# A change to a kernel

A Trainium2 kernel in raw Bass for eight cores. Each change is traced through the code before it is run; then its result is given, and at the end why.

## The inputs

From the reference program:

~~~python
D_MODEL = 1024
BATCH = 1
SEQ = 1024
DEPTH = 1
CHUNK = 64
Q_BLOCK = 2 * CHUNK
D_MIX = D_MODEL
D_CONV = D_MIX // 4
D_POOL = D_MIX // 4
D_ATTN = D_MIX // 2
N_HEADS = 8
HEAD_DIM = D_ATTN // N_HEADS
CONV_K = 31
POOL_WINDOWS = (2, 4, 8, 16)
N_POOL_GROUPS = len(POOL_WINDOWS)
POOL_GROUP = D_POOL // N_POOL_GROUPS
D_FF = ((8 * D_MODEL // 3 + 127) // 128) * 128
FFN_CONV_K = 3
D_IN = 2 * D_CONV + D_POOL + 3 * D_ATTN
EPS = 1e-6
kernel_name = "hybrid_conv_pool_stickbreak_block"
_drawn_inputs = setup_inputs
def setup_inputs(seed: int = 0) -> dict:
    key = jax.random.key(seed)
    ks = jax.random.split(key, 20)
    f32 = jnp.float32
    nrm = lambda k, shape, s: jax.random.normal(k, shape, f32) * s
    return {
        "x": jax.random.normal(ks[0], (BATCH, SEQ, D_MODEL), f32),
        "norm1_g": 1.0 + nrm(ks[1], (DEPTH, D_MODEL), 0.05),
        "w_in": nrm(ks[2], (DEPTH, D_MODEL, D_IN), D_MODEL ** -0.5),
        "conv_dw_w": nrm(ks[3], (DEPTH, CONV_K, D_CONV), CONV_K ** -0.5),
        "conv_dw_b": nrm(ks[4], (DEPTH, D_CONV), 0.02),
        "conv_ln_g": 1.0 + nrm(ks[5], (DEPTH, D_CONV), 0.05),
        "conv_ln_b": nrm(ks[6], (DEPTH, D_CONV), 0.02),
        "conv_pw_w": nrm(ks[7], (DEPTH, D_CONV, D_CONV), D_CONV ** -0.5),
        "conv_pw_b": nrm(ks[8], (DEPTH, D_CONV), 0.02),
        "pool_w": nrm(ks[9], (DEPTH, N_POOL_GROUPS, POOL_GROUP, POOL_GROUP), POOL_GROUP ** -0.5),
        "pool_scale": 1.0 + nrm(ks[10], (DEPTH, D_POOL), 0.1),
        "w_out": nrm(ks[11], (DEPTH, D_MIX, D_MODEL), D_MIX ** -0.5),
        "norm2_g": 1.0 + nrm(ks[12], (DEPTH, D_MODEL), 0.05),
        "ffn_up": nrm(ks[13], (DEPTH, D_MODEL, 2 * D_FF), D_MODEL ** -0.5),
        "ffn_dw_w": nrm(ks[14], (DEPTH, FFN_CONV_K, D_FF), FFN_CONV_K ** -0.5),
        "ffn_dw_b": nrm(ks[15], (DEPTH, D_FF), 0.02),
        "ffn_down": nrm(ks[16], (DEPTH, D_FF, D_MODEL), D_FF ** -0.5),
        "final_g": 1.0 + nrm(ks[17], (D_MODEL,), 0.05),
    }
def setup_inputs(seed=0):
    import zlib
    import numpy as np
    out = dict(_drawn_inputs(seed))
    spreads = {}
    factors = {'conv_dw_b': 5.548,
     'conv_ln_g': 3.306,
     'conv_ln_b': 8.0,
     'conv_pw_b': 6.597,
     'ffn_dw_b': 5.833}
    for name, (base, spread) in spreads.items():
        noise = np.random.default_rng([zlib.crc32(name.encode()), seed]).standard_normal(out[name].shape)
        drawn = base * np.exp(spread * noise) if base else spread * noise
        out[name] = __import__('jax').numpy.asarray(drawn.astype(out[name].dtype))
    for name, factor in factors.items():
        out[name] = (out[name] * factor).astype(out[name].dtype)
    return out
~~~

## The kernel

This version passes the check below. Parts that the changes do not touch are left out, as marked.

~~~python
from contextlib import ExitStack
from itertools import islice
import concourse.bass as bass
from concourse import mybir
F32 = mybir.dt.float32
F32R = mybir.dt.float32r
BF16 = mybir.dt.bfloat16
ALU = mybir.AluOpType
ACT = mybir.ActivationFunctionType
P = 128
CORES = 8
S = 1024
D = 1024
KT = D // P
TT = S // P
BANK = 512
HEADS = 8
PAIRS = HEADS // 2
DH = 64
D_ATTN = HEADS * DH
CONV_K = 31
POOL_WINDOWS = (2, 4, 8, 16)
D_CONV = 256
D_FF = 2816
FT = D_FF // P
GRP = 4
NG = -(-FT // GRP)
DOWN_V = 3
FFN_K = 3
HALO = FFN_K - 1
EXT = P + HALO
TAIL = EXT + CONV_K - 1
PTAIL = EXT + max(POOL_WINDOWS) - 1
HROWS = 32
HKEYS = S - P
EPS = 1e-6
MASK = -float(2 ** 17)
SCALE = DH ** -0.5
VEC = {}
_at = 0
for _name, _n in (("conv_w", 2 * CONV_K), ("conv_b", 2), ("ln_g", 2), ("ln_b", 2),
                  ("pw_b", 2), ("pool_scale", 2), ("ffn_w", FFN_K * FT), ("ffn_b", FT), ("halo_keep", 1),
                  ("inv_count", 2 * EXT)):
    VEC[_name] = _at
    _at += _n
NVEC = _at
OWN_GATE, OWN_A, OWN_POOL, OWN_Q, NOWN = 0, 2, 4, 6, 10
OWN_SLOTS = 6
WARM_STEPS = 14
W_RING = 3
W_SLOTS = W_RING + 2
ROW_STEP = 3
ROW_OWN, ROW_BANK = 2, 2
X_SLOTS = 6
HT = TT // 2
JOBS = ["V0", "V1", "V2", "V3", "V4", "V5", "V6", "V7", "AV0", "PW0", "AV1", "PW1", "AV2", "AV3"]
JOB = {name: n for n, name in enumerate(JOBS)}
SIDE = ("POOL0", "LN_SUM", "POOL1", "LN_VAR")
SIDE_BANK0 = 2
JOB_BANK0 = 4
MIX_JOB = ["PW0", "PW1", "POOL0", "POOL1", "AV0", "AV1", "AV2", "AV3"]
MIX_ORDER = (2, 3, 4, 0, 5, 1, 6, 7)
EARLY = 2
def group_tiles(g):
    return list(range(GRP * g, min(GRP * (g + 1), FT)))
def build(nc, io):
    out = io["out"]
    with ExitStack() as ctx:
        def sem(name):
            return ctx.enter_context(nc.semaphore(name))
        def sb(where, name, shape, dt=F32):
            return where.enter_context(nc.sbuf_tensor(name, shape, dt))
        psum = ctx.enter_context(nc.psum_tensor("psum", [P, 8, BANK], F32))
        bank = [psum[:, b, :] for b in range(8)]
# ... lines 75 to 81 left out
        ones = sb(ctx, "ones", [P, P])
        eps = sb(ctx, "eps", [P, 1])
        with ExitStack() as w:
            rstd_row = sb(w, "rstd_row", [P, S])
# ... lines 86 to 88 left out
        mixT = sb(ctx, "mixT", [P, KT, EXT])
# ... lines 90 to 142 left out
            wout = sb(w, "wout", [P, KT, D])
# ... lines 144 to 163 left out
        with ExitStack() as w:
# ... lines 165 to 171 left out
            inner = sb(w, "inner", [P, GRP, P])
        aT = sb(ctx, "aT", [P, HEADS, TT, EXT])
        w_raw = sb(ctx, "w_raw", [P, W_RING, D_ATTN])
        x1sq = xog
        down_raw = [down_raw_a[:, 0, :], down_raw_a[:, 1, :], down_raw_b[:, 0, :], down_raw_b[:, 1, :]]
        names = """x_high x_low w_high w_low k_step k_ready k_read k_high k_low q_high q_low
            squared var_ready root_ready rstd_ready ones_rounded diag_ready row_ready row_read ones_set own_scaled own_ready own_read sig_done u_done halo_set conv_ready
            pool_mean job_ready z_ready z_read stick_done tr_ready tr_read at_zero
            ln_centred ln_squared ln_scaled ln_affine swish_done
            x1_ready x1_added x1g_done x1_squared sum2_set x1_high x1_low sum2_ready var2_ready root2_ready rstd2_ready
            col_ready col_set gate_ready gate_read taps_done gelu_done val_high val_low val_ready val_scaled
            valT_ready inner_done inner_high inner_low down_high down_low_v down_low_p down_done
            y_ready fin_squared fin_part fg_halved y_gained fin_root fin_rstd act_step dve_step pool_step""".split()
        s = {n: sem(n) for n in names}
        job_read = [sem(f"job_read{b}") for b in range(2)]
        side_ready = {name: sem(f"side_ready_{name}") for name in SIDE}
        side_read = {name: sem(f"side_read_{name}") for name in SIDE}
        y_done = [sem(f"y_done{h}") for h in range(2)]
        dma = {}
        for name, slots in (("vecs", 1), ("consts", 1), ("gains", 1), ("small", 2), ("x", X_SLOTS),
                            ("wk", KT), ("wv", W_SLOTS), ("xn", TT), ("own", OWN_SLOTS), ("wout", KT),
                            ("gate", TT), ("val", 2), ("down", 4), ("xo", 1), ("fg", 1), ("y", 2)):
            dma[name] = [sem(f"{name}_loaded{n}") for n in range(slots)]
        def vcol(name, n=0, k=1):
            return vecs[:, VEC[name] + n:VEC[name] + n + k]
        class Own:
            def __init__(self, eng, name):
                self.eng, self.sem, self.n = eng, s[name], 0
            def mark(self, ins):
                ins.then_inc(self.sem, 1)
                self.n += 1
            def wait(self):
                self.eng.wait_ge(self.sem, self.n)
            def done(self, ins):
                self.mark(ins)
                self.wait()
        def weight_rows(k):
            if k < KT:
                return wk_raw[:, k, :]
            slot = (k - KT) % W_SLOTS
            return w_raw[:, slot, :] if slot < W_RING else (w_raw_b, w_raw_c)[slot - W_RING][:]
        def wait_weights(eng, k):
            if k < KT:
                eng.wait_ge(dma["wk"][k], 16)
            else:
                eng.wait_ge(dma["wv"][(k - KT) % W_SLOTS], 16 * ((k - KT) // W_SLOTS + 1))
        def token_rows(t):
            return (xn_a, xn_b)[t // HT][:, t % HT, :]
        def wait_job_read(eng, name):
            n = JOB[name]
            if n >= 2:
                eng.wait_ge(job_read[n % 2], n // 2)
        def wait_job_read_out(eng, name):
            eng.wait_ge(job_read[JOB[name] % 2], JOB[name] // 2 + 1)
        def job_bank(name):
            return bank[JOB_BANK0 + JOB[name] % 2]
        def side_bank(name):
            return bank[SIDE_BANK0 + SIDE.index(name) % 2][:, 0:EXT]
        def wait_side_bank(eng, name):
            n = SIDE.index(name)
            if n >= 2:
                eng.wait_ge(side_read[SIDE[n - 2]], 1)
            else:
                eng.wait_ge(s["z_read"], HEADS)
        def wait_down_low(eng, f):
            g, n = divmod(f, GRP)
            if n < DOWN_V:
                eng.wait_ge(s["down_low_v"], DOWN_V * g + n + 1)
            else:
                eng.wait_ge(s["down_low_p"], (GRP - DOWN_V) * g + n - DOWN_V + 1)
        def key_bank(b):
            h, c = divmod(b, PAIRS)
            return c, slice(h * BANK, (h + 1) * BANK)
        def early_rows(n):
            return v_nat[:, 2 * n:2 * n + 2, D_ATTN:]
        def out_weights(n, j):
            if n < EARLY:
                return early_rows(n)[:, j // PAIRS, (j % PAIRS) * P:(j % PAIRS + 1) * P]
            return wout[:, MIX_ORDER[n], j * P:(j + 1) * P]
        def own_bank(j):
            return {ROW_OWN: ROW_BANK + 1, ROW_OWN + 1: ROW_BANK}.get(j, j % 8)
        def group_cols(g):
            return P * len(group_tiles(g))
        def down_part(part, f, h=None):
            g, n = divmod(f, GRP)
            if g < NG - 1:
                rows = (down_hi, down_lo)[part][:, n, :].rearrange("p (q c) -> p q c", c=BANK // 2)
            else:
                rows = (val_hi, val_lo)[part][:, 4 * n:4 * n + 4, BANK // 2:]
            return rows if h is None else rows[:, 2 * h:2 * h + 2, :]
        def quarters(cols):
            return cols.rearrange("p (q c) -> p q c", c=BANK // 2)
        block = ctx.enter_context(nc.Block())
        @block.sync
        def _(sp):
            def load(name, slot, dst, src):
                sp.dma_start(dst, src).then_inc(dma[name][slot], 16)
            def load_weights(k):
                if k < KT:
                    load("wk", k, weight_rows(k), io["wk"][k])
                    return
                if k >= KT + W_SLOTS:
                    sp.wait_ge(s["w_low"], k - W_SLOTS + 1)
                load("wv", (k - KT) % W_SLOTS, weight_rows(k), io["wv"][k - KT])
            def load_x(n):
                h, k = divmod(n, KT)
                if n >= X_SLOTS:
                    sp.wait_ge(s["x_low"], n - X_SLOTS + 1)
                if n >= KT + X_SLOTS:
                    sp.wait_ge(s["own_scaled"], n - X_SLOTS - KT + 1)
                load("x", n % X_SLOTS, x_raw[:, n % X_SLOTS, :], io["xT"][k][:, h * BANK:(h + 1) * BANK])
            def load_rows(t):
                load("xn", t, token_rows(t), io["xn"][t])
            def load_own(j):
                if j >= OWN_SLOTS:
                    sp.wait_ge(s["own_ready"], j - OWN_SLOTS + 1)
                load("own", j % OWN_SLOTS, own_w[:, j % OWN_SLOTS], io["own_w"][j])
# ... lines 289 to 310 left out
            def load_gate(f):
                load("gate", f % TT, gate_w[:, f % TT], io["gate_w"][f])
            def load_val(g):
                n = group_cols(g)
                src = io["val_w"][g] if n == BANK else io["val_w_last"]
                load("val", g % 2, val_raw[:, g % 2, :, 0:n], src)
            def load_down(f):
                if f >= 4:
                    wait_down_low(sp, f - 4)
                load("down", f % 4, down_raw[f % 4], io["down_w"][f])
            for t in range(TT - 1):
                sp.wait_ge(s["job_ready"], JOB[f"V{t}"] + 1)
                load_gate(t)
                if t % 2 == 1 and t < 2 * EARLY:
                    k = MIX_ORDER[t // 2]
                    load("wout", k, early_rows(t // 2), io["wout"][k].rearrange("p (h c) -> p h c", h=2))
            sp.wait_ge(s["tr_ready"], 2 * (HEADS + 1))
            load_val(0)
            sp.wait_ge(s["job_ready"], JOB["V7"] + 1)
# ... lines 330 to 347 left out
            sp.wait_ge(y_done[1], 1)
            sp.dma_start(out[:, BANK:], fg[:, BANK:]).then_inc(dma["y"][1], 16)
            for h in range(2):
                sp.wait_ge(dma["y"][h], 16)
        @block.gpsimd
        def _(pool):
            own = Own(pool, "pool_step")
            tt = nc.gpsimd.tensor_tensor
            nc.gpsimd.memset(eps[:], EPS).then_inc(s["ones_set"], 1)
            nc.gpsimd.memset(ones[:], 1.0).then_inc(s["ones_set"], 1)
            nc.gpsimd.memset(q_halo[:], 0.0).then_inc(s["ones_set"], 1)
            pool.wait_ge(s["ones_set"], 2)
            nc.gpsimd.tensor_copy(ones_r[:], ones[:]).then_inc(s["ones_rounded"], 1)
            pool.wait_ge(dma["consts"][0], 16)
            nc.gpsimd.tensor_copy(consts_b[:], consts[:]).then_inc(s["ones_set"], 1)
            pool.wait_ge(dma["gains"][0], 16)
            for k in range(KT):
                n = KT + k
                pool.wait_ge(dma["x"][n % X_SLOTS], 16 * (n // X_SLOTS + 1))
                nc.gpsimd.tensor_scalar(xog[:, k, :], x_raw[:, n % X_SLOTS, BANK - TAIL:], gains[:, 0, k:k + 1], None,
                                        ALU.mult).then_inc(s["own_scaled"], 1)
# ... lines 369 to 375 left out
            for a in range(2):
# ... lines 377 to 379 left out
                pool.wait_ge(s["halo_set"], a + 1)
            pool.wait_ge(dma["vecs"][0], 16)
            def shifted_sum(dst, src, part, tiles, lag, lo):
                own.done(tt(dst[part, tiles, lo:], src[part, tiles, lo:], src[part, tiles, lo - lag:PTAIL - lag], ALU.add))
# ... lines 384 to 390 left out
            def mean(part, i, src):
                own.done(tt(src[part, i, t0:], src[part, i, t0:], vcol("inv_count", i * EXT, EXT)[part], ALU.mult))
                tt(win_a[part, i, t0:], src[part, i, t0:], pool_in[part, i, t0:],
                   ALU.subtract).then_inc(s["pool_mean"], 1)
                means[0] += 1
                pool.wait_ge(s["pool_mean"], means[0])
# ... lines 397 to 401 left out
            mean(upper, 1, win_b)
            pool.wait_ge(s["z_ready"], HEADS)
            nc.gpsimd.memset(aT[:, :, TT - 1, 0:HALO], 0.0).then_inc(s["at_zero"], 1)
            for b in range(KT // 2):
# ... lines 406 to 414 left out
        def _(pe):
            mm = nc.tensor.matmul
            def three(dst, lhs, rhs, first, last, **check):
                for n, (a, b) in enumerate(((0, 0), (0, 1), (1, 0))):
                    ins = mm(dst, lhs[a], rhs[b], start=(first and n == 0), stop=(last and n == 2), **check)
                return ins
            def key_product(h, k, c, a, b):
                return mm(bank[PAIRS * h + c].rearrange("p (t n) -> p t n", n=P), (w_hi, w_lo)[a][:, k, c * P:(c + 1) * P],
                          (x_hi, x_lo)[b][:, HT * h:HT * (h + 1), k, :], start=(k == 0 and a + b == 0),
                          stop=(k == KT - 1 and a == 1))
# ... lines 425 to 440 left out
            def rstd_rows(h, b):
                pe.wait_ge(s["diag_ready"], h + 1)
                pe.wait_ge(s["ones_rounded"], 1)
                for part in range(2):
                    ins = mm(bank[b], ones_r[:], diag[:, part].rearrange("p t n -> p (t n)"), start=(part == 0),
                             stop=(part == 1))
                ins.then_inc(s["row_ready"], 1)
# ... lines 448 to 461 left out
            for j in range(NOWN):
                pe.wait_ge(dma["own"][j % OWN_SLOTS], 16 * (j // OWN_SLOTS + 1))
                if j == ROW_OWN:
                    pe.wait_ge(s["k_read"], ROW_BANK + 1)
# ... lines 466 to 477 left out
            def values(t, halfway=None):
                name = f"V{t}"
                if t == 0:
                    pe.wait_ge(s["w_low"], 2 * KT)
                    pe.wait_ge(s["own_read"], 6)
                wait_job_read(pe, name)
                for k in range(KT):
                    if k == KT // 2 and halfway is not None:
                        halfway()
                    ins = three(job_bank(name), [x[:, t, k, :] for x in (x_hi, x_lo)],
                                [w[:, k, :] for w in (w_hi, w_lo)], k == 0, k == KT - 1)
                ins.then_inc(s["job_ready"], 1)
            def scores(p):
                if p == 0:
                    pe.wait_ge(s["k_low"], 2 * PAIRS)
                    pe.wait_ge(s["q_low"], 1)
                    pe.wait_ge(s["own_read"], NOWN)
                    pe.wait_ge(s["ones_set"], 4)
                else:
                    pe.wait_ge(s["z_read"], 2 * p)
                for h in range(2):
                    cols = slice(h * BANK, (h + 1) * BANK)
                    for n, (queries, keys) in enumerate(((q_hi, k_hi), (q_hi, k_lo), (q_lo, k_hi))):
                        for a in range(2):
                            rows = slice(DH * a, DH * (a + 1))
                            mm(bank[2 * a + h], queries[rows, p, :], keys[rows, p, cols], start=(n == 0),
                               stop=(n == 2 and h == 0))
                for a in range(2):
                    mm(bank[2 * a + 1][:, BANK - P:], consts_b[:, 0, :], consts_b[:, 1, :],
                       start=False, stop=True).then_inc(s["z_ready"], 1)
            def halo_scores():
                pe.wait_ge(s["halo_set"], 2)
                pe.wait_ge(s["z_read"], HEADS)
                for h, n in ((0, BANK), (1, HKEYS - BANK)):
                    for p in range(PAIRS):
                        mm(bank[h][HROWS * p:HROWS * (p + 1), 0:n], q_halo[:, p, :],
                           kT[:, p, h * BANK:h * BANK + n], start=True, stop=(h == 0))
                mm(bank[1][:, HKEYS - BANK - P:HKEYS - BANK], consts_b[:, 0, :], consts_b[:, 2, :],
                   start=False, stop=True).then_inc(s["z_ready"], 1)
            def transposes(u):
                pe.wait_ge(s["stick_done"], u + 1)
                for h in range(2):
                    n = 2 * u + h
                    if n >= 2:
                        pe.wait_ge(s["tr_read"], n - 1)
                    tiles = range(4 * h, 4 * h + 4) if u < HEADS else range(4 * h, min(4 * h + 4, HKEYS // P))
                    for t in tiles:
                        ins = nc.tensor.transpose(bank[6 + h][:, (t % 4) * P:(t % 4 + 1) * P],
                                                  take[:, u % 4, t * P:(t + 1) * P], ident)
                    ins.then_inc(s["tr_ready"], 1)
            def channel_sums(name, src):
                wait_side_bank(pe, name)
                for i in range(2):
                    ins = mm(side_bank(name), ones[:], src(i), start=(i == 0), stop=(i == 1))
                ins.then_inc(side_ready[name], 1)
            def pool_maps(i):
                wait_side_bank(pe, f"POOL{i}")
                pe.wait_ge(s["pool_mean"], 4)
                pe.wait_ge(dma["small"][1], 16)
                mm(side_bank(f"POOL{i}"), pool_bd[:, i, :], win_a[:, i, PTAIL - EXT:],
                   start=True, stop=True).then_inc(side_ready[f"POOL{i}"], 1)
            def pointwise(m):
                wait_job_read(pe, f"PW{m}")
                pe.wait_ge(s["swish_done"], 2)
                pe.wait_ge(dma["small"][0], 16)
                for k in range(2):
                    ins = mm(job_bank(f"PW{m}")[:, 0:EXT], pw[:, k, m * P:(m + 1) * P], acc[:, k, 0, :],
                             start=(k == 0), stop=(k == 1))
                ins.then_inc(s["job_ready"], 1)
            def weighted_values(p):
                name = f"AV{p}"
                wait_job_read(pe, name)
                if p == 0:
                    pe.wait_ge(s["tr_read"], 2 * (HEADS + 1))
                    pe.wait_ge(s["at_zero"], 1)
                    wait_job_read_out(pe, "V5")
                    wait_job_read_out(pe, "V6")
                for t in range(TT):
                    if p == 0 and t == TT - 1:
                        wait_job_read_out(pe, "V7")
                    for a in range(2):
                        c = DH * (2 * p + a)
                        ins = mm(job_bank(name)[DH * a:DH * (a + 1), 0:EXT], v_nat[:, t, c:c + DH],
                                 aT[:, 2 * p + a, t, :], start=(t == 0), stop=(t == TT - 1))
                ins.then_inc(s["job_ready"], 1)
            values(0)
            scores(0)
            values(1)
            scores(1)
            values(2)
            transposes(0)
            scores(2)
            values(3, lambda: transposes(1))
            transposes(2)
            scores(3)
            values(4, lambda: transposes(3))
            transposes(4)
            values(5, lambda: transposes(5))
            pool_maps(0)
            halo_scores()
            transposes(6)
            pe.wait_ge(s["conv_ready"], 2)
            channel_sums("LN_SUM", lambda i: acc[:, i, 0, :])
            values(6, lambda: transposes(7))
            pool_maps(1)
            pe.wait_ge(s["ln_squared"], 2)
            channel_sums("LN_VAR", lambda i: ln_sq[:, i, :])
            values(7, lambda: transposes(HEADS))
            def mix_rows(n):
                k = MIX_ORDER[n]
                if n == 0:
                    pe.wait_ge(s["z_read"], HEADS + 1)
                    pe.wait_ge(side_read["POOL1"], 1)
                    pe.wait_ge(side_read["LN_VAR"], 1)
                pe.wait_ge(dma["wout"][k], 16)
                if MIX_JOB[k] in SIDE:
                    pe.wait_ge(side_read[MIX_JOB[k]], 1)
                else:
                    wait_job_read_out(pe, MIX_JOB[k])
                for j in range(KT):
                    ins = mm(bank[j // 2][:, (j % 2) * 256:(j % 2) * 256 + EXT], out_weights(n, j),
                             mixT[:, k, :], start=(n == 0 and j % 2 == 0), stop=(n == KT - 1),
                             skip_group_check=True)
                    if n == KT - 1 and j % 2 == 1:
                        ins.then_inc(s["x1_ready"], 1)
            weighted_values(0)
            pointwise(0)
            weighted_values(1)
            mix_rows(0)
            pointwise(1)
            weighted_values(2)
            mix_rows(1)
            mix_rows(2)
            weighted_values(3)
            for n in range(3, KT):
                mix_rows(n)
            def gate(g):
                if g > 1:
                    val_transposes(g - 1)
                for f in group_tiles(g)[::2]:
                    m = f // 2
                    if m >= 2:
                        pe.wait_ge(s["gate_read"], m - 1)
                    for i in range(2):
                        pe.wait_ge(dma["gate"][(f + i) % TT], 16 * ((f + i) // TT + 1))
                    for k in range(KT):
                        if f == 0:
                            pe.wait_ge(s["x1g_done"], k + 1)
                        for i in range(2):
                            ins = mm(bank[4 + m % 2][:, i * 256:i * 256 + EXT], gate_w[:, (f + i) % TT, k, :], x1g[:, k, :],
                                     start=(k == 0 and i == 0), stop=(k == KT - 1), skip_group_check=True)
                    ins.then_inc(s["gate_ready"], 1)
                    if f == 0:
                        pe.wait_ge(s["sum2_set"], 1)
                        mm(bank[6][:, 0:EXT], ones[:], sum2[:], start=True, stop=True).then_inc(s["sum2_ready"], 1)
                    if f == GRP:
                        val_transposes(0)
# ... lines 635 to 647 left out
            def val_transposes(g):
                pe.wait_ge(s["val_scaled"], g + 1)
                if g == 0:
                    pe.wait_ge(s["col_set"], 1)
                else:
                    pe.wait_ge(s["inner_done"], g)
                for n in range(len(group_tiles(g))):
                    ins = nc.tensor.transpose(bank[7][:, n * P:(n + 1) * P], val_rows[:, n * P:(n + 1) * P], ident)
                ins.then_inc(s["valT_ready"], 1)
            def down_half(f, h):
                g, n = divmod(f, GRP)
                return three(quarters(bank[h]), [x[:, g % 2, n, :] for x in (inner_hi, inner_lo)],
                             [down_part(a, f, h) for a in range(2)], False, f == FT - 1, skip_group_check=True)
            def down(f):
                if f % GRP == 0:
                    pe.wait_ge(s["inner_low"], f // GRP + 1)
                wait_down_low(pe, f)
                for h in range(2):
                    ins = down_half(f, h)
                ins.then_inc(s["down_done"], 1)
            gate(0)
            val(0)
            pe.wait_ge(s["rstd2_ready"], 1)
            mm(bank[7][:, 0:1], rstd2[:, HALO:], consts[:, 0, 0:1], start=True, stop=True).then_inc(s["col_ready"], 1)
            for g in range(NG - 1):
                gate(g + 1)
# ... lines 674 to 689 left out
        def _(act):
            own = Own(act, "act_step")
            A = nc.scalar.activation
            def warm_up(function):
                own.done(A(warm[:], eps[:], function))
            def w_high(k):
                wait_weights(act, k)
                if 0 <= k - KT < KT - 1:
                    act.wait_ge(s["k_step"], k - KT + 1)
                elif k == 2 * KT - 1:
                    act.wait_ge(s["k_ready"], 2 * PAIRS)
                A(w_hi[:, k % KT, :], weight_rows(k), ACT.Copy).then_inc(s["w_high"], 1)
            def x_high(n):
                h, k = divmod(n, KT)
                act.wait_ge(dma["x"][n % X_SLOTS], 16 * (n // X_SLOTS + 1))
                A(x_hi[:, HT * h:HT * (h + 1), k, :], x_raw[:, n % X_SLOTS, :].rearrange("p (t n) -> p t n", n=P), ACT.Copy,
                  scale=gains[:, 0, k:k + 1]).then_inc(s["x_high"], 1)
            def squares(t):
                act.wait_ge(dma["xn"][t], 16)
                A(token_rows(t), token_rows(t), ACT.Square, accum_out=ss[:, t:t + 1]).then_inc(s["squared"], 1)
            def roots(h):
                cols = slice(HT * h, HT * (h + 1))
                act.wait_ge(s["var_ready"], h + 1)
                A(root[:, cols], var[:, cols], ACT.Sqrt).then_inc(s["root_ready"], 1)
            act.dma_start(gains[:], io["gains"]).then_inc(dma["gains"][0], 16)
            act.wait_ge(s["ones_set"], 1)
            warm_up(ACT.Sqrt)
            act.wait_ge(dma["gains"][0], 16)
            for n in range(2 * KT):
                if n < KT:
# ... lines 720 to 739 left out
            def wait_job(name):
                act.wait_ge(s["job_ready"], JOB[name] + 1)
                return job_bank(name)
            def values_out(t):
                src = wait_job(f"V{t}")
                A(v_nat[:, t, 0:D_ATTN], src, ACT.Copy, scale=rstd[:, t:t + 1]).then_inc(job_read[JOB[f"V{t}"] % 2], 1)
            def squeeze(u):
                n, b = (S, 2 * (u % 2)) if u < HEADS else (HKEYS, 0)
                act.wait_ge(s["z_ready"], u + 1)
                if u >= 4:
                    act.wait_ge(s["tr_ready"], 2 * (u - 3))
                if u >= 2:
                    act.wait_ge(s["stick_done"], u - 1)
                z = psum[:, b:b + 2, :].rearrange("p b n -> p (b n)")[:, 0:n]
                A(take[:, u % 4, 0:n], z, ACT.Sigmoid, scale=SCALE)
                A(keep[:, u % 2, 0:n], z, ACT.Sigmoid, scale=-SCALE).then_inc(s["z_read"], 1)
            def transposed_out(u):
                for h in range(2):
                    act.wait_ge(s["tr_ready"], 2 * u + h + 1)
                    src = bank[6 + h].rearrange("p (t n) -> p t n", n=P)
                    if u < HEADS:
                        A(aT[:, u, 4 * h:4 * h + 4, HALO:], src, ACT.Copy).then_inc(s["tr_read"], 1)
                        continue
                    tiles = range(4 * h, min(4 * h + 4, HKEYS // P))
                    for t in tiles:
                        rows = src[:, t % 4, :].rearrange("p (k r) -> p k r", r=HROWS)[:, :, 0:2 * HALO]
                        ins = A(aT[:, :, t, 0:HALO].rearrange("p (k a) c -> p k a c", a=2),
                                rows.rearrange("p k (a c) -> p k a c", c=HALO), ACT.Copy)
                    ins.then_inc(s["tr_read"], 1)
            def mix_out(name, k, **affine):
                src = wait_job(name)
                kind = ACT.Identity if "bias" in affine else ACT.Copy
                own_read = job_read[JOB[name] % 2]
                A(mixT[:, k, :], src[:, 0:EXT], kind, **affine).then_inc(own_read, 1)
            def pool_out(i):
                act.wait_ge(side_ready[f"POOL{i}"], 1)
                A(mixT[:, 2 + i, :], side_bank(f"POOL{i}"), ACT.Copy,
                  scale=vcol("pool_scale", i)).then_inc(side_read[f"POOL{i}"], 1)
            act.wait_ge(s["own_read"], NOWN)
            A(q_hi[:], q[:, :, HALO:], ACT.Copy).then_inc(s["q_high"], 1)
            values_out(0)
            squeeze(0)
            squeeze(1)
            values_out(1)
            squeeze(2)
            squeeze(3)
            values_out(2)
            transposed_out(0)
            squeeze(4)
            transposed_out(1)
            squeeze(5)
            values_out(3)
            transposed_out(2)
            squeeze(6)
            transposed_out(3)
            squeeze(7)
            values_out(4)
            transposed_out(4)
            transposed_out(5)
            values_out(5)
            pool_out(0)
            squeeze(8)
            transposed_out(6)
            warm_up(ACT.Sqrt)
            for i in range(2):
                if i == 0:
                    act.wait_ge(s["ln_centred"], 1)
                else:
                    act.wait_ge(side_read["LN_SUM"], 1)
                A(ln_sq[:, i, :], acc[:, i, 0, :], ACT.Square).then_inc(s["ln_squared"], 1)
            transposed_out(7)
            values_out(6)
            pool_out(1)
            act.wait_ge(side_ready["LN_VAR"], 1)
            act.wait_ge(s["ones_set"], 1)
            A(ln_root[:], side_bank("LN_VAR"), ACT.Sqrt, scale=1.0 / D_CONV,
              bias=eps[:]).then_inc(side_read["LN_VAR"], 1)
            warm_up(ACT.Sigmoid)
            transposed_out(8)
            for i in range(2):
                act.wait_ge(s["ln_scaled"], i + 1)
                A(ln_sq[:, i, :], acc[:, i, 0, :], ACT.Sigmoid, scale=vcol("ln_g", i),
                  bias=vcol("ln_b", i)).then_inc(s["ln_affine"], 1)
                A(acc[:, i, 1, :], acc[:, i, 0, :], ACT.Identity, scale=vcol("ln_g", i),
                  bias=vcol("ln_b", i)).then_inc(s["ln_affine"], 1)
            values_out(7)
            mix_out("AV0", 4)
            mix_out("PW0", 0, bias=vcol("pw_b", 0))
            mix_out("AV1", 5)
            mix_out("PW1", 1, bias=vcol("pw_b", 1))
            mix_out("AV2", 6)
            mix_out("AV3", 7)
            def val_high(g):
                n = group_cols(g)
                act.wait_ge(dma["val"][g % 2], 16 * (g // 2 + 1))
                if g == 0:
                    act.wait_ge(s["job_ready"], JOB["AV3"] + 1)
                else:
                    act.wait_ge(s["val_ready"], g)
                for c in range(4):
                    k = slice(2 * c, 2 * c + 2)
                    A(val_hi[:, k, 0:n], val_raw[:, g % 2, k, 0:n], ACT.Copy).then_inc(s["val_high"], 1)
            val_high(0)
            warm_up(ACT.Sqrt)
            act.wait_ge(dma["vecs"][0], 16)
            for j in range(KT):
                act.wait_ge(s["x1_added"], j // 2 + 1)
                A(x1g[:, j, :], x1T[:, j, :], ACT.Copy, scale=gains[:, 1, j:j + 1]).then_inc(s["x1g_done"], 1)
            act.wait_ge(s["x1g_done"], KT)
            A(x1_hi[:], x1g[:, :, HALO:], ACT.Copy).then_inc(s["x1_high"], 1)
# ... lines 850 to 852 left out
            def down_high(g):
                for f in group_tiles(g):
                    act.wait_ge(dma["down"][f % 4], 16 * (f // 4 + 1))
                    if f < GRP:
                        act.wait_ge(s["x1_ready"], KT // 2)
                    elif f < GRP * (NG - 1):
                        act.wait_ge(s["down_done"], f - GRP + 1)
                    else:
                        act.wait_ge(s["val_ready"], NG - 1)
                    A(down_part(0, f), quarters(down_raw[f % 4]), ACT.Copy).then_inc(s["down_high"], 1)
            for g in range(NG):
# ... lines 864 to 870 left out
                if g == 0:
                    act.wait_ge(s["col_set"], 1)
                A(val_rows[:, 0:n], bank[6][:, 0:n], ACT.Copy, scale=rstd2_col[:]).then_inc(s["val_scaled"], 1)
                if g + 1 < NG:
                    val_high(g + 1)
# ... lines 876 to 890 left out
            act.wait_ge(s["fin_part"], 1)
            A(fin[:, 3:4], fin[:, 1:2], ACT.Sqrt, scale=1.0 / D, bias=fin[:, 0:1]).then_inc(s["fin_root"], 1)
            act.wait_ge(s["y_gained"], 1)
            act.wait_ge(s["fin_rstd"], 1)
            A(fg[:, 0:BANK], fg[:, 0:BANK], ACT.Copy, scale=fin[:, 5:6]).then_inc(y_done[0], 1)
            act.wait_ge(y_done[0], 1)
            act.dma_start(out[:, 0:BANK], fg[:, 0:BANK]).then_inc(dma["y"][0], 16)
        @block.vector
        def _(dve):
            own = Own(dve, "dve_step")
            tsc, stt, tt = nc.vector.tensor_scalar, nc.vector.scalar_tensor_tensor, nc.vector.tensor_tensor
            def w_low(k):
                dve.wait_ge(s["w_high"], k + 1)
                tt(w_lo[:, k % KT, :], weight_rows(k), w_hi[:, k % KT, :].bitcast(F32),
                   ALU.subtract).then_inc(s["w_low"], 1)
            def x_low(n):
                h, k = divmod(n, KT)
                tiles = slice(HT * h, HT * (h + 1))
                dve.wait_ge(s["x_high"], n + 1)
                stt(x_lo[:, tiles, k, :], x_raw[:, n % X_SLOTS, :].rearrange("p (t n) -> p t n", n=P),
                    gains[:, 0, k:k + 1], x_hi[:, tiles, k, :].bitcast(F32), ALU.mult,
                    ALU.subtract).then_inc(s["x_low"], 1)
            def inverse_root(v, r, t, dst, wait_root, fix=None):
                wait_root()
                own.done(nc.vector.reciprocal(r, r))
                own.done(stt(t, r, -0.5, r, ALU.mult, ALU.mult))
                own.done(tt(t, t, v, ALU.mult))
                return stt(dst, t, 1.5, r, ALU.add, ALU.mult)
            dve.wait_ge(dma["gains"][0], 16)
            for n in range(2 * KT):
                if n < KT:
                    w_low(n)
                x_low(n)
            def row_scale(h):
                cols = slice(HT * h, HT * (h + 1))
                dve.wait_ge(s["squared"], HT * (h + 1))
                tsc(var[:, cols], ss[:, cols], 1.0 / D, EPS, ALU.mult, ALU.add).then_inc(s["var_ready"], 1)
                inverse_root(var[:, cols], root[:, cols], tmp[:, cols], rstd[:, cols],
                             lambda: dve.wait_ge(s["root_ready"], h + 1)).then_inc(s["rstd_ready"], 1)
# ... lines 930 to 936 left out
            def keys_out(h, b):
                dve.wait_ge(s["row_ready"], h + 1)
                nc.vector.tensor_copy(rstd_row[:, h * BANK:(h + 1) * BANK], bank[b]).then_inc(s["row_read"], 1)
                dve.wait_ge(s["row_read"], h + 1)
                for n in range(PAIRS * h, PAIRS * (h + 1)):
                    c, cols = key_bank(n)
                    dve.wait_ge(s["k_ready"], n + 1)
                    tt(kT[:, c, cols], bank[n], rstd_row[:, cols], ALU.mult).then_inc(s["k_read"], 1)
            dve.wait_ge(dma["consts"][0], 16)
            row_scale(0)
            keys_out(0, 7)
# ... lines 948 to 950 left out
            keys_out(1, ROW_BANK)
            dve.wait_ge(dma["vecs"][0], 16)
            tap_order = iter([(i, k) for i in range(2) for k in range(CONV_K)])
            last_tap = {}
            def taps(count):
                for i, k in islice(tap_order, count):
                    rows, w, total = conv_u[:, i, k:k + EXT], vcol("conv_w", i * CONV_K + k), acc[:, i, k % 2, :]
                    if k == 0:
                        ins = tsc(total, rows, w, vcol("conv_b", i), ALU.mult, ALU.add)
                    elif k == 1:
                        ins = tsc(total, rows, w, None, ALU.mult)
                    else:
                        dve.wait_ge(own.sem, last_tap[i, k % 2])
                        ins = stt(total, rows, w, total, ALU.mult, ALU.add)
                    own.mark(ins)
                    last_tap[i, k % 2] = own.n
                    if k == CONV_K - 1:
                        own.wait()
                        tt(acc[:, i, 0, :], acc[:, i, 0, :], acc[:, i, 1, :], ALU.add).then_inc(s["conv_ready"], 1)
            def own_out(j, dst, n):
                dve.wait_ge(s["own_ready"], j + 1)
                tt(dst, bank[own_bank(j)][:, 0:n], rstd_row[:, S - n:], ALU.mult).then_inc(s["own_read"], 1)
# ... lines 973 to 991 left out
            for p in range(PAIRS):
                own_out(OWN_Q + p, q[:, p, :], EXT)
            dve.wait_ge(s["q_high"], 1)
            tt(q_lo[:], q[:, :, HALO:], q_hi[:].bitcast(F32), ALU.subtract).then_inc(s["q_low"], 1)
            taps(18)
            def stick(u):
                n = S if u < HEADS else HKEYS
                dve.wait_ge(s["z_read"], u + 1)
                back = keep[:, u % 2, 0:n][:, ::-1]
                own.done(nc.vector.tensor_tensor_scan(back, back, back, 1.0, ALU.mult, ALU.bypass))
                rows = take[:, u % 4, 0:n - 1]
                tt(rows, rows, keep[:, u % 2, 1:n], ALU.mult).then_inc(s["stick_done"], 1)
            for u in range(HEADS):
                stick(u)
                taps(5)
            dve.wait_ge(side_ready["LN_SUM"], 1)
            stt(acc[:, 0, 0, :], side_bank("LN_SUM"), -1.0 / D_CONV, acc[:, 0, 0, :], ALU.mult,
                ALU.add).then_inc(s["ln_centred"], 1)
            stt(acc[:, 1, 0, :], side_bank("LN_SUM"), -1.0 / D_CONV, acc[:, 1, 0, :], ALU.mult,
                ALU.add).then_inc(side_read["LN_SUM"], 1)
            stick(HEADS)
            dve.wait_ge(side_read["LN_VAR"], 1)
            own.done(nc.vector.reciprocal(ln_rstd[:], ln_root[:]))
            for i in range(2):
                tt(acc[:, i, 0, :], acc[:, i, 0, :], ln_rstd[:], ALU.mult).then_inc(s["ln_scaled"], 1)
            for i in range(2):
                dve.wait_ge(s["ln_affine"], 2 * i + 2)
                tt(acc[:, i, 0, :], ln_sq[:, i, :], acc[:, i, 1, :], ALU.mult).then_inc(s["swish_done"], 1)
            def val_low(g):
                n = group_cols(g)
                for c in range(4):
                    dve.wait_ge(s["val_high"], 4 * g + c + 1)
                    k = slice(2 * c, 2 * c + 2)
                    tt(val_lo[:, k, 0:n], val_raw[:, g % 2, k, 0:n], val_hi[:, k, 0:n].bitcast(F32),
                       ALU.subtract).then_inc(s["val_low"], 1)
            val_low(0)
            dve.wait_ge(dma["xo"][0], 16)
            for b in range(KT // 2):
                dve.wait_ge(s["x1_ready"], b + 1)
                tt(x1T[:, 2 * b:2 * b + 2, :], bank[b].rearrange("p (j n) -> p j n", j=2)[:, :, 0:EXT],
                   xo[:, 2 * b:2 * b + 2, :], ALU.add).then_inc(s["x1_added"], 1)
            dve.wait_ge(s["x1_squared"], KT // 2)
            nc.vector.tensor_reduce(sum2[:], x1sq[:, :, 0:EXT].rearrange("p k t -> p t k"), mybir.AxisListType.X,
                                    ALU.add).then_inc(s["sum2_set"], 1)
            dve.wait_ge(s["x1_high"], 1)
            tt(x1_lo[:], x1g[:, :, HALO:], x1_hi[:].bitcast(F32), ALU.subtract).then_inc(s["x1_low"], 1)
            dve.wait_ge(s["sum2_ready"], 1)
            tsc(var2[:], bank[6][:, 0:EXT], 1.0 / D, EPS, ALU.mult, ALU.add).then_inc(s["var2_ready"], 1)
            own.done(inverse_root(var2[:], root2[:], tmp2[:], rstd2[:], lambda: dve.wait_ge(s["root2_ready"], 1)))
            tsc(rstd2[:, 0:HALO], rstd2[:, 0:HALO], vcol("halo_keep"), None, ALU.mult).then_inc(s["rstd2_ready"], 1)
            def gate_taps(g):
                tiles = group_tiles(g)
                for m in range(0, len(tiles), 2):
# ... lines 1045 to 1047 left out
                    scale = rstd2[:].unsqueeze(1).broadcast_to([P, 2, EXT])
                    tt(gate_rows[:, m:m + 2, :], src, scale, ALU.mult).then_inc(s["gate_read"], 1)
                    dve.wait_ge(s["gate_read"], f // 2 + 1)
                    for step in range(FFN_K):
                        for i in range(2):
                            h = hidden[:, g % 2, m + i, :]
                            rows, w = gate_rows[:, m + i, step:step + P], vcol("ffn_w", FFN_K * (f + i) + step)
                            if step == 0:
                                own.mark(tsc(h, rows, w, vcol("ffn_b", f + i), ALU.mult, ALU.add))
                                continue
                            dve.wait_ge(own.sem, own.n - (1 if step == 1 or i == 0 else 0))
                            ins = stt(h, rows, w, h, ALU.mult, ALU.add)
                            if step == 1:
# ... lines 1061 to 1063 left out
            def down_low(g):
                for f in group_tiles(g)[:DOWN_V]:
                    dve.wait_ge(s["down_high"], f + 1)
                    tt(down_part(1, f), quarters(down_raw[f % 4]), down_part(0, f).bitcast(F32),
                       ALU.subtract).then_inc(s["down_low_v"], 1)
# ... lines 1069 to 1091 left out
            fg_0, fg_1 = fg[:, 0:BANK], fg[:, BANK:]
            dve.wait_ge(dma["fg"][0], 16)
            tsc(fg_1, fg_1, -0.5, None, ALU.mult).then_inc(s["fg_halved"], 1)
            dve.wait_ge(s["fin_squared"], 1)
            stt(fg_0, bank[0], -0.5, fg_0, ALU.mult, ALU.mult).then_inc(s["y_gained"], 1)
            tsc(fin[:, 0:1], fin[:, 0:1], 1.0 / D, EPS, ALU.mult, ALU.add).then_inc(s["fin_part"], 1)
            dve.wait_ge(s["fin_squared"], 2)
            dve.wait_ge(s["fin_part"], 1)
# ... lines 1100 to 1103 left out
            own.done(stt(fin[:, 4:5], r, fin[:, 2:3], r, ALU.mult, ALU.mult))
            stt(fin[:, 5:6], fin[:, 4:5], -3.0, r, ALU.add, ALU.mult).then_inc(s["fin_rstd"], 1)
            dve.wait_ge(s["fin_rstd"], 1)
            dve.wait_ge(s["fg_halved"], 1)
            stt(fg_1, bank[1], fin[:, 5:6], fg_1, ALU.mult, ALU.mult).then_inc(y_done[1], 1)
def _per_channel(a):
    import numpy as np
    a = np.asarray(a)
    a = a.reshape(a.shape[:-1] + (a.shape[-1] // P, P))
    return np.ascontiguousarray(np.moveaxis(np.moveaxis(a, -1, 0), -1, 1)).reshape(P, -1)
def _column_tiles(w, width):
    import numpy as np
    return np.ascontiguousarray(w.reshape(KT, P, -1, width).transpose(2, 1, 0, 3))
def kernel(x, norm1_g, w_in, conv_dw_w, conv_dw_b, conv_ln_g, conv_ln_b, conv_pw_w, conv_pw_b, pool_w, pool_scale,
# ... lines 1118 to 1169 left out
    io = {n[3:]: nc.dram_tensor(n, a.shape, mybir.dt.from_np(a.dtype), kind="ExternalInput").ap()
          for n, a in in_maps[0].items()}
    io["out"] = nc.dram_tensor("out", (P, D), F32, kind="ExternalOutput").ap()
# ... lines 1173 to 1176 left out
~~~

## The check

Each version is built for the chip and then run in the instruction-level simulator with its race detector on. The run must end, and the outputs must be finite and agree with the reference within bounds. A version can fail by a data race, a semaphore race, a deadlock, NaN or inf, wrong values, a read of memory that it has not written, or a refusal by the build. The simulator fills memory that was never written with NaN and refuses most reads of bytes that still belong to an earlier tile.

## Change 1, to the kernel above

~~~diff
--- before.py
+++ after.py
@@ -184,8 +184,8 @@
             y_ready fin_squared fin_part fg_halved y_gained fin_root fin_rstd act_step dve_step pool_step""".split()
         s = {n: sem(n) for n in names}
         job_read = [sem(f"job_read{b}") for b in range(2)]
-        side_ready = {name: sem(f"side_ready_{name}") for name in SIDE}
-        side_read = {name: sem(f"side_read_{name}") for name in SIDE}
+        side_ready = sem("side_ready")
+        side_read = [sem(f"side_read{b}") for b in range(2)]
         y_done = [sem(f"y_done{h}") for h in range(2)]
         dma = {}
         for name, slots in (("vecs", 1), ("consts", 1), ("gains", 1), ("small", 2), ("x", X_SLOTS),
@@ -226,11 +226,20 @@
         def job_bank(name):
             return bank[JOB_BANK0 + JOB[name] % 2]
         def side_bank(name):
-            return bank[SIDE_BANK0 + SIDE.index(name) % 2][:, 0:EXT]
+            n = SIDE.index(name)
+            if n < 2:
+                return bank[SIDE_BANK0 + n][:, 0:EXT]
+            return job_bank("V6")[:, (n - 2) * 256:(n - 2) * 256 + EXT]
+        def wait_side(eng, name):
+            eng.wait_ge(side_ready, SIDE.index(name) + 1)
+        def wait_side_read(eng, name):
+            n = SIDE.index(name)
+            eng.wait_ge(side_read[n % 2], n // 2 + 1)
+        def side_read_of(name):
+            return side_read[SIDE.index(name) % 2]
         def wait_side_bank(eng, name):
-            n = SIDE.index(name)
-            if n >= 2:
-                eng.wait_ge(side_read[SIDE[n - 2]], 1)
+            if SIDE.index(name) >= 2:
+                wait_job_read_out(eng, "V6")
             else:
                 eng.wait_ge(s["z_read"], HEADS)
         def wait_down_low(eng, f):
@@ -529,13 +538,13 @@
                 wait_side_bank(pe, name)
                 for i in range(2):
                     ins = mm(side_bank(name), ones[:], src(i), start=(i == 0), stop=(i == 1))
-                ins.then_inc(side_ready[name], 1)
+                ins.then_inc(side_ready, 1)
             def pool_maps(i):
                 wait_side_bank(pe, f"POOL{i}")
                 pe.wait_ge(s["pool_mean"], 4)
                 pe.wait_ge(dma["small"][1], 16)
                 mm(side_bank(f"POOL{i}"), pool_bd[:, i, :], win_a[:, i, PTAIL - EXT:],
-                   start=True, stop=True).then_inc(side_ready[f"POOL{i}"], 1)
+                   start=True, stop=True).then_inc(side_ready, 1)
             def pointwise(m):
                 wait_job_read(pe, f"PW{m}")
                 pe.wait_ge(s["swish_done"], 2)
@@ -552,6 +561,8 @@
                     pe.wait_ge(s["at_zero"], 1)
                     wait_job_read_out(pe, "V5")
                     wait_job_read_out(pe, "V6")
+                    wait_side_read(pe, "POOL1")
+                    wait_side_read(pe, "LN_VAR")
                 for t in range(TT):
                     if p == 0 and t == TT - 1:
                         wait_job_read_out(pe, "V7")
@@ -560,6 +571,22 @@
                         ins = mm(job_bank(name)[DH * a:DH * (a + 1), 0:EXT], v_nat[:, t, c:c + DH],
                                  aT[:, 2 * p + a, t, :], start=(t == 0), stop=(t == TT - 1))
                 ins.then_inc(s["job_ready"], 1)
+            def mix_rows(n):
+                k = MIX_ORDER[n]
+                if n == 0:
+                    pe.wait_ge(s["z_read"], HEADS + 1)
+                    wait_side_read(pe, "LN_SUM")
+                pe.wait_ge(dma["wout"][k], 16)
+                if MIX_JOB[k] in SIDE:
+                    wait_side_read(pe, MIX_JOB[k])
+                else:
+                    wait_job_read_out(pe, MIX_JOB[k])
+                for j in range(KT):
+                    ins = mm(bank[j // 2][:, (j % 2) * 256:(j % 2) * 256 + EXT], out_weights(n, j),
+                             mixT[:, k, :], start=(n == 0 and j % 2 == 0), stop=(n == KT - 1),
+                             skip_group_check=True)
+                    if n == KT - 1 and j % 2 == 1:
+                        ins.then_inc(s["x1_ready"], 1)
             values(0)
             scores(0)
             values(1)
@@ -579,37 +606,22 @@
             pe.wait_ge(s["conv_ready"], 2)
             channel_sums("LN_SUM", lambda i: acc[:, i, 0, :])
             values(6, lambda: transposes(7))
+            mix_rows(0)
             pool_maps(1)
             pe.wait_ge(s["ln_squared"], 2)
             channel_sums("LN_VAR", lambda i: ln_sq[:, i, :])
             values(7, lambda: transposes(HEADS))
-            def mix_rows(n):
-                k = MIX_ORDER[n]
-                if n == 0:
-                    pe.wait_ge(s["z_read"], HEADS + 1)
-                    pe.wait_ge(side_read["POOL1"], 1)
-                    pe.wait_ge(side_read["LN_VAR"], 1)
-                pe.wait_ge(dma["wout"][k], 16)
-                if MIX_JOB[k] in SIDE:
-                    pe.wait_ge(side_read[MIX_JOB[k]], 1)
-                else:
-                    wait_job_read_out(pe, MIX_JOB[k])
-                for j in range(KT):
-                    ins = mm(bank[j // 2][:, (j % 2) * 256:(j % 2) * 256 + EXT], out_weights(n, j),
-                             mixT[:, k, :], start=(n == 0 and j % 2 == 0), stop=(n == KT - 1),
-                             skip_group_check=True)
-                    if n == KT - 1 and j % 2 == 1:
-                        ins.then_inc(s["x1_ready"], 1)
+            mix_rows(1)
             weighted_values(0)
             pointwise(0)
             weighted_values(1)
-            mix_rows(0)
+            mix_rows(2)
             pointwise(1)
             weighted_values(2)
-            mix_rows(1)
-            mix_rows(2)
+            mix_rows(3)
+            mix_rows(4)
             weighted_values(3)
-            for n in range(3, KT):
+            for n in range(5, KT):
                 mix_rows(n)
             def gate(g):
                 if g > 1:
@@ -772,9 +784,9 @@
                 own_read = job_read[JOB[name] % 2]
                 A(mixT[:, k, :], src[:, 0:EXT], kind, **affine).then_inc(own_read, 1)
             def pool_out(i):
-                act.wait_ge(side_ready[f"POOL{i}"], 1)
+                wait_side(act, f"POOL{i}")
                 A(mixT[:, 2 + i, :], side_bank(f"POOL{i}"), ACT.Copy,
-                  scale=vcol("pool_scale", i)).then_inc(side_read[f"POOL{i}"], 1)
+                  scale=vcol("pool_scale", i)).then_inc(side_read_of(f"POOL{i}"), 1)
             act.wait_ge(s["own_read"], NOWN)
             A(q_hi[:], q[:, :, HALO:], ACT.Copy).then_inc(s["q_high"], 1)
             values_out(0)
@@ -805,15 +817,15 @@
                 if i == 0:
                     act.wait_ge(s["ln_centred"], 1)
                 else:
-                    act.wait_ge(side_read["LN_SUM"], 1)
+                    wait_side_read(act, "LN_SUM")
                 A(ln_sq[:, i, :], acc[:, i, 0, :], ACT.Square).then_inc(s["ln_squared"], 1)
             transposed_out(7)
             values_out(6)
             pool_out(1)
-            act.wait_ge(side_ready["LN_VAR"], 1)
+            wait_side(act, "LN_VAR")
             act.wait_ge(s["ones_set"], 1)
             A(ln_root[:], side_bank("LN_VAR"), ACT.Sqrt, scale=1.0 / D_CONV,
-              bias=eps[:]).then_inc(side_read["LN_VAR"], 1)
+              bias=eps[:]).then_inc(side_read_of("LN_VAR"), 1)
             warm_up(ACT.Sigmoid)
             transposed_out(8)
             for i in range(2):
@@ -1004,13 +1016,13 @@
             for u in range(HEADS):
                 stick(u)
                 taps(5)
-            dve.wait_ge(side_ready["LN_SUM"], 1)
+            wait_side(dve, "LN_SUM")
             stt(acc[:, 0, 0, :], side_bank("LN_SUM"), -1.0 / D_CONV, acc[:, 0, 0, :], ALU.mult,
                 ALU.add).then_inc(s["ln_centred"], 1)
             stt(acc[:, 1, 0, :], side_bank("LN_SUM"), -1.0 / D_CONV, acc[:, 1, 0, :], ALU.mult,
-                ALU.add).then_inc(side_read["LN_SUM"], 1)
+                ALU.add).then_inc(side_read_of("LN_SUM"), 1)
             stick(HEADS)
-            dve.wait_ge(side_read["LN_VAR"], 1)
+            wait_side_read(dve, "LN_VAR")
             own.done(nc.vector.reciprocal(ln_rstd[:], ln_root[:]))
             for i in range(2):
                 tt(acc[:, i, 0, :], acc[:, i, 0, :], ln_rstd[:], ALU.mult).then_inc(s["ln_scaled"], 1)
~~~

### Trace

1. Hunks in order.
 - Semaphores: `side_ready` becomes one semaphore and `side_read` becomes two, indexed by `SIDE.index(name) % 2`.
 - `side_bank`: POOL0 and LN_SUM stay in banks 2 and 3. POOL1 and LN_VAR go to `job_bank("V6")` at columns 0 and 256. New helpers are `wait_side`, `wait_side_read` and `side_read_of`. `wait_side_bank` for index 2 and 3 waits for V6's read.
 - `channel_sums` and `pool_maps` increment the single `side_ready`.
 - `weighted_values(0)` gains waits for POOL1 and LN_VAR.
 - `mix_rows` is defined earlier. Its n == 0 waits are now `z_read` and LN_SUM.
 - PE order: `mix_rows(0)` follows V6, `mix_rows(1)` follows V7, row 2 follows AV1, rows 3 and 4 follow AV2, and rows 5 to 7 follow AV3.
 - ScalarE and VectorE use the new wait and increment names.

2. Semaphore counts. PE increments `side_ready` in program order POOL0, LN_SUM, POOL1, LN_VAR, giving 1, 2, 3, 4. The waits are index + 1, so ScalarE waits 1, 3 and 4 and VectorE waits 2. There is one producer and its matmuls complete in order, so no later increment can stand for an earlier one.

3. `side_read[0]` gets POOL0 then POOL1, both from ScalarE, for values 1 and 2. `side_read[1]` gets LN_SUM from VectorE and LN_VAR from ScalarE. Can the second arrive first? ScalarE runs `wait_side_read(act, "LN_SUM")`, which is >= 1, before its LN_VAR activation, so the increments are ordered. PE's wait for >= 1 in `mix_rows(0)` precedes the LN_VAR matmul that permits the second increment. VectorE waits for 2. No semaphore race appears.

4. `mix_rows(0)` writes banks 0 to 3.
 - Banks 0 and 1 held halo scores, read by `squeeze(8)`; `z_read >= 9` covers this.
 - Bank 2 held POOL0. `MIX_ORDER[0]` is 2 and `MIX_JOB[2]` is "POOL0", so `wait_side_read(pe, "POOL0")` covers it.
 - Bank 3 held LN_SUM, read twice on VectorE, the second read incrementing `side_read[1]`. The new wait covers it.
 After that, POOL1 and LN_VAR no longer touch banks 2 and 3, so the open accumulation groups are not cleared. Only j even of n = 0 has `start`; the odd column half at 256 finds clear bits and overwrites, then adds.

5. Does the early `mix_rows(0)` deadlock? It needs `squeeze(8)`, which needs `z_ready` 9 (halo_scores, already issued), `tr_ready` 10 (through transposes(4)) and `stick_done` 7. ScalarE reaches it after `pool_out(0)`, which needs only `side_ready` 1. LN_SUM is read after stick(7), which needs `z_read` 8. Nothing needs PE work beyond V6.

6. `pool_maps(1)` waits `job_read[0] >= 4`, since V6 is job 6 and 6 // 2 + 1 = 4. The increments come from `values_out(0)`, (2), (4) and (6). `values_out(6)` follows `transposed_out(7)`, whose transposes ran inside V6. It can finish without POOL1, so this wait closes too.

7. Weights. Rows 0 and 1 read `early_rows(0)` and `early_rows(1)`, loaded after V1 and V3, and PE waits `dma["wout"][k]`. AV reads only columns below 512 of `v_nat`, so they are disjoint. Rows 2 to 7 wait for their loads; the sync lines that load the other wout rows are left out.

8. Later jobs. AV0 is job 8 in bank 4; it now waits for POOL1 and LN_VAR, so its writes come after both ScalarE reads. Row 2 (k = 4, AV0) waits `job_read[0] >= 5`. Row 3 (PW0, job 9) waits `job_read[1] >= 5`, and row 4 (AV1, job 10) waits `job_read[0] >= 6`. All their producers have been issued. V7 uses bank 5, so it does not meet bank 4.

9. Bank 4 between POOL1 and LN_VAR. The writes are `mm(side_bank("POOL1"), ...)` into bank 4, columns 0 to 129, and then two matmuls of LN_VAR into bank 4, columns 256 to 385. The columns do not overlap. Both names pass the same guard, `wait_job_read_out(eng, "V6")`. Is there anything between them that waits for POOL1's read?
 PE does `pool_maps(1)`, then `pe.wait_ge(s["ln_squared"], 2)`, then `channel_sums("LN_VAR", ...)`. ScalarE gives both `ln_squared` increments before `transposed_out(7)` and `values_out(6)`. By the time `pool_maps(1)` has passed its guard at `job_read[0] >= 4`, `ln_squared` is already 2, so that wait holds nothing.

10. ScalarE in turn runs `wait_side(act, "POOL1")`, `side_ready >= 3`, then reads bank 4 columns 0 to 129 over 128 partitions in `pool_out(1)`. The increment to 3 comes with POOL1's completion, while PE goes straight on to LN_VAR in the same bank and all four quadrants. `side_read[0] >= 2` is first waited for by PE in `mix_rows(1)`, after V7, which is too late. The ScalarE read and the TensorE write are therefore unordered.

11. Do disjoint columns save it? The Trainium skill's PSUM page says the collision goes by bank and quadrant, not by address: a TensorE write and a ScalarE read of disjoint columns still collide, with wrong data for the reader. The earlier code had POOL1 in bank 2 and LN_VAR in bank 3, so that overlap was harmless. The timing also favours overlap, since the two PE matmuls are next in the queue when ScalarE is released.

12. Is there an effect on values? LN_VAR's `start=True` clears POOL1's has_written bits but not its data, and POOL1 is a complete single-matmul group, so the sums stand apart from the collision. ScalarE reads LN_VAR only at `side_ready >= 4`, with PE then moving to bank 5.

13. Forecast: counts, waits and the order of the mix rows close. The one open fault is TensorE writing LN_VAR in bank 4 while ScalarE reads POOL1 from bank 4, with no edge between them, which should be reported as a PSUM bank conflict. The remaining doubt is whether the check compares whole banks or only bytes; by bytes alone the version would pass.

Verdict before the run: it fails with a data race (chance of passing: 27 in 100).

### Result

The version failed with a data race.

~~~text
PsumBankConflict: PSUM bank conflict (core 0): Activation READ(psum) and the earlier PE WRITE(psum) both use PSUM bank 4, partitions 0-31, and nothing orders them: the earlier instruction is PE instruction #601 and engine Activation is only synchronized with PE instructions through #599.
Prior Instruction I-1030 :  PE Matmult out=[dt.float32@psum_set+2304:[[4096, 128], [1, 130]]] in=[dt.float32@ln_sq_set+130:[[260, 128], [1, 130]], dt.float32@ones_set:[[128, 128], [1, 128]]] start_tensor_calc=False stop_tensor_calc=True tile_size=(128, 128) tile_position=(0, 0)  update:S[side_ready]++1
Current Instruction I-2033 : ACT Activation wait:S[side_ready]>=3 out=[dt.float32@mixT_set+390:[[1040, 128], [1, 130]]] in=[dt.float32@psum_set+2048:[[4096, 128], [1, 130]], 0, dt.float32@vecs_set+71:[[421, 128], [1, 1]], 0] func=ActivationFunctionType.Copy  update:S[side_read0]++1
~~~

## Trying a fix

Steps 9 and 10 found this: PE #601, at psum_set+2304, is LN_VAR's second matmul in bank 4; I-2033, at +2048, is `pool_out(1)`, synchronized only through POOL1's #599. `wait_side_bank` must make PE await POOL1's read before LN_VAR; no other printed pair lacks that.

~~~diff
--- before.py
+++ after.py
@@ -241,4 +241,6 @@
             if SIDE.index(name) >= 2:
                 wait_job_read_out(eng, "V6")
+                if name == "LN_VAR":
+                    wait_side_read(eng, "POOL1")
             else:
                 eng.wait_ge(s["z_read"], HEADS)
~~~

PE now holds LN_VAR until `side_read[0]` reaches 2, which only ScalarE's reads of POOL0 and POOL1 supply. `pool_out(1)` needs `side_ready` 3, already issued by `pool_maps(1)`, and follows `values_out(6)`, whose inputs precede it, so no cycle appears. LN_VAR's reader finishes before AV0. The remaining risk is a left-out wout load, needed sooner by rows 2 to 4 than before, or a bank reuse that this fault hid. Chance of passing: 88 in 100.

The patched version passed the check.

The run confirms that the added wait orders the two uses of bank 4 and that no second fault appears in the simulator; the patched version was not run on a chip. The patch cures the fault and keeps all of the change. It gives up only the overlap of `pool_out(1)` with LN_VAR, and so with V7, queued behind it. The left-out `wout` loads, which the forecast guessed might fail, stopped nothing.

## Why change 1 failed

The deciding rule, from the Trainium skill's PSUM page, is that two engines' accesses to one bank and quadrant need an order, whatever the columns. Before the change POOL1 had bank 2 and LN_VAR bank 3, and so needed no order between them. By that page a chip is harmed too: an overlap raises `PSUM_COLLISION` and can corrupt the read.

The trace in hindsight. Steps 9 to 11 decided it and hold. The counts that the forecast used also hold when recounted: `side_ready` 3 for POOL1, `job_read[0]` 4 for V6, `side_read[0]` 2 for POOL1 and `tr_ready` 10 for `squeeze(8)`. The result settles the doubt in step 13: the check compares by bank, since the byte ranges reported do not overlap. Step 7 noted that the later `wout` loads are left out; the verdict did not rest on them, and the patched version passed with them unchanged.

To carry over. When a change packs two PSUM results into separate columns of one bank and they share a quadrant, check that something orders the other engine's read of the first and TensorE's write of the second, in either direction; a guard on the bank's previous tenant orders neither against the other.
